# A change to a kernel

A Trainium2 kernel in raw Bass. Each change is traced through the code before it is run; then its result is given, and at the end why.

## The inputs

From the reference program:

~~~python
D_MODEL = 1024
BATCH = 1
SEQ = 512
DEPTH = 2
MIX_WIDTH = 2 * D_MODEL
RET_WIDTH = MIX_WIDTH // 4
SSD_WIDTH = MIX_WIDTH // 2
FOX_WIDTH = MIX_WIDTH // 4
RET_HEAD_DIM = 128
RET_HEADS = RET_WIDTH // RET_HEAD_DIM
SSD_HEAD_DIM = 64
SSD_HEADS = SSD_WIDTH // SSD_HEAD_DIM
SSD_GROUPS = 2
SSD_STATE = 128
CONV_K = 4
CONV_DIM = SSD_WIDTH + 2 * SSD_GROUPS * SSD_STATE
FOX_HEAD_DIM = 64
FOX_HEADS = FOX_WIDTH // FOX_HEAD_DIM
CHUNK = 128
Q_BLOCK = 128
ROPE_BASE = 10000.0
EPS = 1e-6
IN_SIZES = (RET_WIDTH, RET_WIDTH, RET_WIDTH, RET_WIDTH,
            CONV_DIM, SSD_HEADS, SSD_WIDTH,
            FOX_WIDTH, FOX_WIDTH, FOX_WIDTH, FOX_WIDTH,
            FOX_HEADS)
N_IN = sum(IN_SIZES)
IN_OFFSETS = tuple(int(v) for v in np.cumsum(IN_SIZES)[:-1])
D_MIX = D_MODEL
D_FF = 2816
NSA_HEADS = 8
NSA_KV_GROUPS = 2
NSA_HEAD_DIM = 64
NSA_GROUP_SIZE = NSA_HEADS // NSA_KV_GROUPS
NSA_OUT = NSA_HEADS * NSA_HEAD_DIM
NSA_KV_DIM = NSA_KV_GROUPS * NSA_HEAD_DIM
def setup_inputs(seed=0):
    out = dict(first_inputs(seed))
    for name, value in second_inputs(seed + 1).items():
        if name != "x":
            out[name + "_2"] = value
    return out
def setup_inputs(seed=0):
    import zlib
    import numpy as np
    out = dict(_drawn_inputs(seed))
    spreads = {}
    factors = {'norm_g': 5.457,
     'conv_b': 6.82,
     'd_skip': 114.6,
     'ssd_norm_g': 8.0,
     'b_forget': 3.563,
     'final_g': 2.686,
     'cmp_pe_2': 5.096,
     'gla_wa2_2': 3.189,
     'gla_ba_2': 8.0,
     'gla_norm_g_2': 7.535}
    for name, (base, spread) in spreads.items():
        noise = np.random.default_rng([zlib.crc32(name.encode()), seed]).standard_normal(out[name].shape)
        drawn = base * np.exp(spread * noise) if base else spread * noise
        out[name] = __import__('jax').numpy.asarray(drawn.astype(out[name].dtype))
    for name, factor in factors.items():
        out[name] = (out[name] * factor).astype(out[name].dtype)
    return out
~~~

## The kernel

This version passes the check below. Parts that the changes do not touch are left out, as marked.

~~~python
from collections import Counter
from contextlib import ExitStack
import numpy as np
import concourse.bass as bass
from concourse import mybir
from concourse.alu_op_type import AluOpType as ALU
F32 = mybir.dt.float32
F32R = mybir.dt.float32r
I32 = mybir.dt.int32
ACT = mybir.ActivationFunctionType
AX = mybir.AxisListType
P = 128
T = 512
NT = T // P
D = 1024
KD = D // P
DEPTH = 2
UC = 256
UNIT = KD * UC
SLOTS = 2
# ... lines 21 to 43 left out
C0 = dict(ident=(0, 128), ones=(128, 256), triu=(256, 384), causal=(384, 896), freq=(896, 897),
          sign=(897, 898), zero=(898, 899), of_two=(899, 900), of_all=(900, 901))
# ... lines 46 to 52 left out
def split3(ap, a):
    return ap.rearrange("p (a b) -> p a b", a=a)
# ... lines 55 to 58 left out
class Stream:
    def __init__(self, loaded, high, low, offset=0):
        self.loaded, self.high, self.low, self.offset = loaded, high, low, offset
        self.units, self.freed = [], []
# ... lines 63 to 69 left out
    def split(self, n, columns=0):
# ... lines 71 to 88 left out
    def lower(self, pool, raw, parts, upto):
        while self.lowered < min(upto, len(self.units)):
            u = self.lowered
            n = self.units[u][1]
            pool.wait_ge(self.high, u + 1)
            for at in range(0, n, LOWERED):
                to = min(n, at + LOWERED)
                pool.tensor_tensor(parts[:, self.slot(u), 1, at:to], raw[:, self.slot(u), at:to],
                                   parts[:, self.slot(u), 0, at:to].bitcast(F32), ALU.subtract).then_inc(self.low, 1)
            self.lowered += 1
def build(nc, dr, out):
    ctx = ExitStack()
    with ctx:
# ... lines 102 to 107 left out
        def sem(name):
            if stages:
                named[name] += 1
                s = stages[-1].stack.enter_context(nc.semaphore(f"{name}_of_{named[name]}"))
                stages[-1].sems.append(s)
                return s
            s = holder[0].enter_context(nc.semaphore(name))
            scope.append(s)
            return s
# ... lines 117 to 140 left out
        PS = ctx.enter_context(nc.psum_tensor("PS", [P, 8, 512], F32))
# ... lines 142 to 145 left out
        cst = sb("cst", C0N)
# ... lines 147 to 150 left out
        RAW = split3(w_raw[:, :], SLOTS)
        WP = w_parts[:, :].rearrange("p (s a n) -> p s a n", s=SLOTS, a=2)
# ... lines 153 to 155 left out
        def const(name, table=C0, tile=None):
            a, b = table[name]
            return (cst if tile is None else tile)[:, a:b]
# ... lines 159 to 178 left out
            def link(ins):
                n[0] += 1
                ins.then_inc(s, 1)
                eng.wait_ge(s, n[0])
# ... lines 183 to 188 left out
        class Project:
# ... lines 190 to 217 left out
            def run_half(self, pe, j):
# ... lines 219 to 230 left out
                def product(k, a, b, start, stop):
# ... lines 232 to 240 left out
                else:
                    for k in range(kt):
                        for n, (a, b) in enumerate(((0, 0), (0, 1), (1, 0))):
                            last = product(k, a, b, k == n == 0, k == kt - 1 and n == 2)
                last.then_inc(self.projected, 1)
            def begin(self, pe, jobs, x, order=range(KD)):
                for n in range(KD + 1):
                    if n < KD:
                        k = order[n]
                        pe.wait_ge(x.high, n + 1)
                        for j in jobs:
# ... lines 252 to 254 left out
                            for a in range(2):
                                w = WP[:, self.stream.slot(u), a, 0:kt * ncols].rearrange("p (k n) -> p k n", k=kt)
                                pe.matmul(PS[0:m, self.bank(j), :], w[:, k, c:c + m], XS[:, 0, k, :],
                                          start=(n == 0 and a == 0), stop=False)
                    if n:
                        k = order[n - 1]
                        pe.wait_ge(x.low, n)
                        for j in jobs:
                            u, kind, c, m, ncols, kt = self.jobs[j]
                            w = WP[:, self.stream.slot(u), 0, 0:kt * ncols].rearrange("p (k n) -> p k n", k=kt)
# ... lines 265 to 268 left out
            def run(self, pe, j, part, between=None):
# ... lines 270 to 283 left out
                w = [WP[:, self.stream.slot(u), a, 0:kt * ncols].rearrange("p (k n) -> p k n", k=kt) for a in range(2)]
                def product(k, w_, x_, start, stop):
# ... lines 286 to 290 left out
                for k in range(kt):
                    if between and k in between:
                        between[k](pe)
                    if self.opens(j):
                        for x_ in range(2):
                            product(k, 0, x_, k == x_ == 0, False)
                    else:
                        for n, (w_, x_) in enumerate(((0, 0), (0, 1), (1, 0))):
                            last = product(k, w_, x_, k == n == 0, k == kt - 1 and n == 2)
                if self.opens(j):
                    for k in range(kt):
                        pe.wait_ge(self.stream.low, self.stream.split(u, (k + 1) * ncols))
                        last = product(k, 1, 0, False, k == kt - 1)
                last.then_inc(self.projected, 1)
            def after(self, j, act):
                u = self.jobs[j][0] if j >= 0 else -1
                if j + 1 == len(self.jobs) or self.jobs[j + 1][0] != u:
                    self.stream.round(act, act.copy, RAW, WP, u + 1 + SLOTS)
        tokens = lambda a, k: XS[:, a, k, :]
        class Attention:
            def __init__(self, name, heads, q, kf, vf, rows, buf):
                self.heads, self.q, self.kf, self.vf, self.rows = heads, q, kf, vf, rows
# ... lines 313 to 328 left out
            def score(self, pe, s):
# ... lines 330 to 333 left out
                pe.matmul(PS[:, 4 + s % 2, 0:n], self.q[0:self.rows, h, i * P:(i + 1) * P],
                          self.kf(h)[0:self.rows, 0:n], start=True, stop=True).then_inc(self.scored, 1)
# ... lines 336 to 370 left out
            def vector(self, dve, finish_gate, finish_tile):
                def maximum(s):
# ... lines 373 to 376 left out
                    dve.tensor_tensor_reduce(self.sm[:, s % 2, 0:n], PS[:, 4 + s % 2, 0:n],
                                             const("causal")[:, T - n:T], -(FD ** -0.5), 3.0e38,
# ... lines 379 to 397 left out
        class PairedAttention:
# ... lines 399 to 491 left out
            def vector(self, dve, after):
                def maximum(s):
# ... lines 494 to 496 left out
                    for b in range(2):
                        for tile, i, at in self.tiles_of(s):
                            n = (i + 1) * P
                            dve.tensor_tensor_reduce(self.p[:, s % 2, b, at:at + n], PS[:, 2 * (s % 2) + b, at:at + n],
                                                     const("causal")[:, T - n:T], -(HD ** -0.5), 3.0e38, ALU.add, ALU.min,
# ... lines 502 to 514 left out
        COS, SIN = spec[:, C1N:C1N + T], spec[:, C1N + T:C1N + 2 * T]
        first = ExitStack()
        m_all = sb("m_all", 16 * T, stack=first)
        mod = sb("mod", 40, stack=first)
        small = sb("small", 516, stack=first)
        M = split3(m_all[:, :], 16)
        raw_mod = small[:, 500:516]
        stats = small[:, 384:400]
        msb, amul = mod[:, 0:24], mod[:, 24:32]
        NADA, NEARLY = 12, 8
        SHIFT, STATS, DELTA, RSTD = 2, 3, 6, 7
        of_two, of_all = const("of_two"), const("of_all")
        def keep_busy(pe, bank, times):
            for _ in range(times):
                pe.matmul(PS[:, bank, :], ident, cst[:, 0:T], start=True, stop=True)
        def modulated(dve, link):
            link(dve.tensor_tensor(msb[:, 0:16], raw_mod, p1("b_ada")[:, 0:16], ALU.add))
            return dve.scalar_tensor_tensor(amul, msb[:, 8:16], 1.0, p1("norm_g"), ALU.add, ALU.mult)
        class RmsNorm:
# ... lines 534 to 540 left out
            def column(self, pe, n, t):
                for c in range(NT):
                    last = pe.matmul(self.at(n)[:, c:c + 1], t[:, c * P:(c + 1) * P], of_all, start=True, stop=True)
                return last
            def spread_inverse(self, pe, bank, fillers=2):
                for c in range(NT):
                    last = pe.matmul(PS[:, RSTD, c * P:(c + 1) * P], stats[:, 8 + c:9 + c].broadcast_to([P, P]),
                                     ident, start=True, stop=True)
                last.then_inc(self.spread, 1)
# ... lines 550 to 565 stand in the diff
                    act.activation(sq[:, k, :], X[:, k, :], ACT.Square).then_inc(self.squared, 1)
            def root(self, act):
                act.wait_ge(self.spread, 1)
                act.activation(stats[:, 4:8], PS[:, STATS:STATS + NT, 0:1].rearrange("p c o -> p (c o)"), ACT.Sqrt,
                               bias=EPS).then_inc(self.squared, 1)
            def invert(self, dve):
                dve.wait_ge(self.squared, KD + 1)
                dve.reciprocal(stats[:, 8:12], stats[:, 4:8]).then_inc(self.moved, 1)
        class GatheredNorm(RmsNorm):
# ... lines 575 to 577 left out
            def first_sums(self, pe):
                pe.wait_ge(self.moved, KD - 2)
                self.column(pe, 0, self.qsum)
            def last_sums(self, pe, bank, fillers=2):
                pe.wait_ge(*self.got(KD - 2))
                keep_busy(pe, bank, 1)
                pe.wait_ge(self.squared, KD)
                self.column(pe, 1, self.sq[:, 1, :]).then_inc(self.spread, 1)
                keep_busy(pe, bank, 1)
                pe.wait_ge(self.moved, KD)
                self.spread_inverse(pe, bank, fillers)
            def square(self, act, m):
                if m == 0:
                    act.activation(stats[:, 12:13], ones[:, 0:1], ACT.Sqrt)
# ... lines 592 to 596 left out
            def root(self, act):
                act.wait_ge(self.moved, KD - 1)
                act.activation(stats[:, 4:8], stats[:, 0:4], ACT.Sqrt, bias=EPS).then_inc(self.squared, 1)
# ... lines 600 to 606 left out
            def invert(self, dve, link):
                dve.wait_ge(self.spread, 1)
                link(dve.tensor_copy(stats[:, 0:4], self.at(0)))
                dve.tensor_tensor(stats[:, 0:4], stats[:, 0:4], self.at(1), ALU.add).then_inc(self.moved, 1)
                dve.wait_ge(self.squared, KD + 1)
                dve.reciprocal(stats[:, 8:12], stats[:, 4:8]).then_inc(self.moved, 1)
        class Modulated:
            def __init__(self, norm, spreads):
                self.norm, self.spreads = norm, spreads
                self.high, self.low = norm.high, norm.low
            def tile(self, k):
                return M[:, (12 + k) % 16, :]
            def vector(self, dve):
                n = self.norm
                dve.wait_ge(n.spread, self.spreads)
                for k in range(KD + 1):
                    if k < KD:
                        dve.scalar_tensor_tensor(self.tile(k), X[:, k, :], amul[:, k:k + 1], PS[:, RSTD, :],
                                                 ALU.mult, ALU.mult).then_inc(n.scaled, 1)
                    if k:
                        dve.wait_ge(n.high, k)
                        dve.scalar_tensor_tensor(XS[:, 1, k - 1, :], self.tile(k - 1), msb[:, k - 1:k],
                                                 XS[:, 0, k - 1, :].bitcast(F32), ALU.add,
                                                 ALU.subtract).then_inc(n.low, 1)
            def scalar(self, act):
                n = self.norm
                for k in range(KD):
                    act.wait_ge(n.scaled, k + 1)
                    act.activation(XS[:, 0, k, :], self.tile(k), ACT.Identity,
                                   bias=msb[:, k:k + 1]).then_inc(n.high, 1)
# ... lines 637 to 657 left out
        class Streams:
            def __init__(self, l, offset):
# ... lines 660 to 667 left out
                J["rq"] = [proj.feature_major(wu(i), UC, two) for i in (0, 1)][0]
                J["rk"] = [proj.feature_major(wu(i), UC, two) for i in (2, 3)][0]
                J["rg"] = [proj.feature_major(wu(i), UC, two) for i in (4, 5)][0]
                J["rv"] = [proj.token_major(wu(i), UC) for i in (6, 7)][0]
                self.end_r = len(stream.units)
                J["dtf"] = proj.feature_major(drl("w_dtf"), P, [(0, P)])
                J["bc"] = [proj.feature_major(wu(i), UC, two) for i in (8, 9)][0]
                J["xs"] = [proj.feature_major(wu(i), UC, two) for i in range(10, 14)][0]
# ... lines 676 to 678 left out
                J["fq"] = [proj.feature_major(wu(i), UC, two) for i in (18, 19)][0]
                J["fk"] = [proj.feature_major(wu(i), UC, two) for i in (20, 21)][0]
                self.end_in = len(stream.units)
                J["out"] = [proj.feature_major(drl("w_out", i), P, [(0, P)], ktiles=16) for i in range(8)][0]
                proj.banks.update({J["rq"] + 2: 4, J["rq"] + 3: 5, J["out"] + 2: 4})
        class StreamFirst:
            def __init__(self, stream):
                self.stream = stream
            def load_first(self, sp, n):
                self.stream.send(sp, RAW, n + 1)
            def round_first(self, dve, n):
                self.stream.round(dve, dve.tensor_copy, RAW, WP, n + 1)
            def lower_first(self, pool, n):
                self.stream.lower(pool, RAW, WP, n + 1)
        class RetentionBuffers:
            def __init__(self):
                ar = Arena("retention", 15360)
# ... lines 696 to 702 left out
                self.c_row, self.scratch = self.S_[:, 0:D], self.sT_[:, 0:D]
        gate_rows = lambda l, u: of_layer("w_gate", l * (NADA - NEARLY) + u)
        ada_rows = lambda l, u: of_layer("w_next", l * NEARLY + u)
        def dot_rows(dve, rows, scratch, c_row, dst, done, earlier):
            for n in range(2):
                if earlier + n:
                    dve.wait_ge(done, earlier + n)
                dve.tensor_tensor_reduce(scratch, rows[:, n * D:(n + 1) * D], c_row, 1.0, 0.0, ALU.mult, ALU.add,
                                         dst[:, n:n + 1]).then_inc(done, 1)
        def retention(block, l, streams, before, B, free):
            stream, projected, evacuated, proj, J = (streams.stream, streams.projected, streams.evacuated,
                                                     streams.proj, streams.J)
# ... lines 715 to 735 left out
            q4, k4, qd4, v4, kd4 = B.q4, B.k4, B.qd4, B.v4, B.kd4
            sT, S = split3(B.sT_, 4), split3(B.S_, 3)
            raw, swp = split3(B.rr_[:, 0:2 * T], 2), split3(B.rr_[:, 2 * T:4 * T], 2)
# ... lines 739 to 744 left out
            def _(sp):
# ... lines 746 to 748 left out
                stream.send(sp, RAW, 4)
                for n in range(2, NADA - NEARLY):
                    sp.wait_ge(s_gu, 2 * (n - 1))
                    sp.dma_start(gate[:, n % 2, 0:UNIT], gate_rows(l, n)).then_inc(s_gl[n % 2], 16)
                    stream.send(sp, RAW, 4 + n - 1)
                stream.send(sp, RAW, streams.end_r + 2 * SLOTS)
            @block.gpsimd
            def _(pool):
                if not l:
                    pool.wait_ge(stream.low, stream.split(1))
                stream.lower(pool, RAW, WP, streams.end_r + SLOTS)
# ... lines 760 to 812 left out
            def _(act):
                before.scalar(act)
                for j in range(nj):
# ... lines 816 to 825 left out
                    elif j < jv:
                        act.activation(M[:, j - jg, :], b, ACT.Silu).then_inc(evacuated, 1)
                    else:
                        u, t = divmod(j - jv, NT)
                        act.copy(v4[:, t, u * UC:(u + 1) * UC], b[:, 0:UC]).then_inc(evacuated, 1)
# ... lines 831 to 840 left out
            def _(dve):
                link = chain(dve, s_rv)
                before.vector(dve)
                for j in range(8):
                    dve.wait_ge(evacuated, j + 1)
                    link(dve.tensor_tensor(raw[:, j % 2, :], raw[:, j % 2, :], COS, ALU.mult))
                    link(dve.tensor_tensor(swp[:, j % 2, :], swp[:, j % 2, :], SIN, ALU.mult))
# ... lines 848 to 853 left out
                    if j % 2:
                        n = j // 2
                        dve.wait_ge(s_gl[n % 2], 16 * (n // 2 + 1))
                        dot_rows(dve, gate[:, n % 2, :], B.scratch, B.c_row, msb[:, 16 + 2 * n:18 + 2 * n],
                                 s_gu, 2 * n)
                dve.wait_ge(s_gu, 2 * (NADA - NEARLY))
# ... lines 860 to 884 left out
        def scan_and_attend(block, l, streams, norm, after):
# ... lines 886 to 894 left out
            s_nl = [sem(f"next_ada_loaded_{i}") for i in range(3)]
            s_nc, s_ns, s_nu = sem("c_row_loaded"), sem("c_row_activated"), sem("next_ada_used")
# ... lines 897 to 929 left out
            rows = split3(late[:, 4 * D:6 * D], 2)
# ... lines 931 to 964 left out
            c_row, scratch = rows_of_c
            mixed_parts = lambda a, k: (low16 if a else xs16)[:, k, :]
            @block.sync
            def _(sp):
# ... lines 969 to 971 left out
                if nxt:
                    sp.dma_start(par[:, 0:P1N], of_layer("par1", l + 1)).then_inc(s_par, 16)
                    sp.wait_ge(s_fe, NT)
                    sp.dma_start(c_row, dr["c_row"]).then_inc(s_nc, 16)
                    sp.wait_ge(parts.low, 16)
                    for u in range(NEARLY):
                        if u >= 3:
                            sp.wait_ge(s_nu, 2 * (u - 2))
                        sp.dma_start(next_ada[:, u % 3, :], ada_rows(l + 1, u)).then_inc(s_nl[u % 3], 16)
                        stream.send(sp, RAW, streams.end_in + 2 * SLOTS + u + 1)
                else:
                    sp.dma_start(par[:, 0:KD], dr["final_g"]).then_inc(s_par, 16)
                    sp.dma_start(spec[:, 0:C2N], dr["c2"]).then_inc(s_par, 16)
# ... lines 985 to 1008 left out
            def _(pe):
# ... lines 1010 to 1119 left out
                def product(j, k_, w_, x_, start, stop):
# ... lines 1121 to 1153 left out
            def _(act):
                def evacuate(j):
# ... lines 1156 to 1175 left out
                    elif j < jz:
                        act.activation(fox_g[:, j - jg - NT, :], b, ACT.Silu).then_inc(evacuated, 2)
                    elif j < jq:
# ... lines 1179 to 1182 left out
                        act.activation(zt[:, n % 2, :], b, ACT.Silu).then_inc(evacuated, 2)
# ... lines 1184 to 1189 left out
                def activate(n):
# ... lines 1191 to 1194 left out
                    act.activation(dst, acc[:, n % 2, :], ACT.Silu).then_inc(s_si, 1)
# ... lines 1196 to 1223 left out
                def load_decays(s):
                    c, g = steps[s]
                    source = decay_rows[c:c + 1, g * D:(g + 1) * D].broadcast_to([P, D])
                    act.dma_start(rows[:, s % 2, :], source).then_inc(s_dr[s % 2], 16)
# ... lines 1228 to 1263 left out
                act.dma_start(q[64:104, :, :], dr["aug_q"].rearrange("p (h t) -> p h t", h=FH)).then_inc(s_aug, 16)
                act.dma_start(k[64:104, :, :], dr["aug_k"].rearrange("p (h t) -> p h t", h=FH)).then_inc(s_aug, 16)
# ... lines 1266 to 1298 left out
                if nxt:
                    act.wait_ge(s_nc, 16)
                    act.activation(c_row, c_row, ACT.Silu).then_inc(s_ns, 1)
# ... lines 1302 to 1306 left out
            def _(dve):
# ... lines 1308 to 1440 left out
                def next_rows(u):
                    dve.wait_ge(s_nl[u % 3], 16 * (u // 3 + 1))
                    dot_rows(dve, next_ada[:, u % 3, :], scratch, c_row, raw_mod[:, 2 * u:2 * u + 2], s_nu, 2 * u)
                for m in range(KD):
# ... lines 1445 to 1455 left out
                    if nxt and m < KD - 1:
# ... lines 1457 to 1460 left out
                        if m == KD - 2:
                            dve.wait_ge(s_nu, 2 * NEARLY)
                            dve.wait_ge(s_par, 16)
                            modulated(dve, link).then_inc(s_nu, 1)
# ... lines 1465 to 1478 left out
        class LayerNorm:
# ... lines 1480 to 1493 left out
            def column(self, pe, n, t):
                for c in range(NT):
                    last = pe.matmul(self.at(n)[:, c:c + 1], t[:, c * P:(c + 1) * P], of_all, start=True, stop=True)
                return last
# ... lines 1498 to 1503 left out
            def last_sums(self, pe, bank, fillers=2):
# ... lines 1505 to 1507 left out
                self.column(pe, 2, X[:, KD - 1, :]).then_inc(self.spread, 1)
                pe.wait_ge(self.squared, KD)
                self.column(pe, 3, self.sq[:, 1, :]).then_inc(self.spread, 1)
# ... lines 1511 to 1519 left out
            def square(self, act, before=None):
# ... lines 1521 to 1533 left out
                act.activation(columns[:, 4:8], columns[:, 0:4], ACT.Sqrt, bias=LN_EPS).then_inc(self.squared, 1)
# ... lines 1535 to 1537 left out
            def gather(self, dve, evacuate, before, behind, scaled=False):
# ... lines 1539 to 1606 left out
                dve.reciprocal(columns[:, 8:12], square).then_inc(self.moved, 1)
# ... lines 1608 to 1643 left out
        NU = len(FFN_UNITS)
# ... lines 1645 to 1648 left out
        class FeedForward:
# ... lines 1650 to 1682 left out
            def load_first(self, sp, n):
                sp.dma_start(RAW[:, self.slot(n), :], self.source(n)).then_inc(self.loaded[n], 16)
            def round_first(self, dve, n):
                dve.wait_ge(self.loaded[n], 16)
                dve.tensor_copy(WP[:, self.slot(n), 0, :], RAW[:, self.slot(n), :]).then_inc(self.high, 1)
# ... lines 1688 to 1693 left out
            def lower(self, pool, u, raw, high, low):
                n = self.size(u)
                pool.wait_ge(self.high, self.cast_count(u))
                for at in range(0, n, LOWERED):
                    to = min(n, at + LOWERED)
                    last = pool.tensor_tensor(low[:, at:to], raw[:, at:to], high[:, at:to].bitcast(F32), ALU.subtract)
                last.then_inc(self.low, 1)
# ... lines 1701 to 1705 left out
            def build(self, block, before, after):
# ... lines 1707 to 1722 left out
                units = range(NU)
# ... lines 1724 to 1762 left out
                def _(sp):
                    def send_small(d):
                        if d >= 2:
                            sp.wait_ge(self.small_low, d - 1)
                        sp.dma_start(small_raw[:, d % 2, :], dr["w_part"][2 * self.l + half, d]).then_inc(
                            self.small_loaded[d % 2], 16)
                    for u in range(2, NU - 1):
                        sp.wait_ge(*self.raw_free(u - 2))
                        sp.dma_start(RAW[:, slot(u % 2), 0:self.size(u)], self.source(u)).then_inc(self.loaded[u % 2], 16)
                        if u == 3:
                            if half == 0:
                                sp.wait_ge(*before.finished)
                                sp.dma_start(par[:, 0:P2N], dr["par2"][self.l]).then_inc(self.s_par, 16)
# ... lines 1776 to 1809 left out
                def _(pe):
                    def product(b, g, k, w, x, start, stop):
# ... lines 1812 to 1814 left out
                    def unit(b):
                        for g in range(2):
# ... lines 1817 to 1819 left out
                            last.then_inc(self.product, 1)
# ... lines 1821 to 1833 left out
                    def run_quad(u, q):
# ... lines 1835 to 1843 left out
                        def multiply(w, x, n, first):
# ... lines 1845 to 1848 left out
                            last.then_inc(self.product, 1)
# ... lines 1850 to 1877 left out
                    def run_final(u, n):
# ... lines 1879 to 1892 left out
                        if n == 0:
# ... lines 1894 to 1896 left out
                            for e in range(2):
                                run(e, range(kt - LATE, kt)).then_inc(self.product, 1)
                        else:
                            for e in range(2):
                                m = 2 * n + e
                                pe.wait_ge(self.added, PARTIALS + m - 1)
                                run(e, range(kt)).then_inc(self.product, 1)
# ... lines 1904 to 1908 left out
                    for k in range(KD + 1):
# ... lines 1910 to 1914 left out
                        if k:
                            pe.wait_ge(before.low, k)
                            for g in range(2):
                                last = product(0, g, k - 1, 0, 1, False, k == KD)
                                if k == KD:
                                    last.then_inc(self.product, 1)
# ... lines 1921 to 1939 left out
                def _(act):
                    def tile_unit(u):
# ... lines 1942 to 1944 left out
                        act.activation(gs[:, u % 2, :], PS[:, 2 * (u % 2), :], ACT.Silu).then_inc(self.activated, 1)
                    def tile_high(u):
# ... lines 1947 to 1949 left out
                        act.copy(WP[:, b, 0, :], RAW[:, b, :]).then_inc(self.high, 1)
                    def hidden_high(count, tile):
                        act.wait_ge(self.ready, count)
# ... lines 1953 to 1958 left out
                    def raw_high(u, q):
# ... lines 1960 to 1962 left out
                        act.copy(WP[:, b, 0, :], RAW[:, b, :]).then_inc(self.wide, 1)
# ... lines 1964 to 1976 left out
                    def gate(at, source, sem_, value):
                        act.wait_ge(sem_, value)
                        act.activation(at, source, ACT.Silu).then_inc(self.activated, 1)
# ... lines 1980 to 2012 left out
                def _(dve):
# ... lines 2014 to 2097 left out
                    def by_gate(q, at, up, step, count, value):
                        dve.wait_ge(self.activated, CONV + 3 * (q // 2) + step)
                        dve.wait_ge(count, value)
# ... lines 2101 to 2203 left out
        def mix_tokens(block, l, streams, before, mixing):
# ... lines 2205 to 2255 left out
            s_pd, s_pm, s_pw = (sem("pool_" + x) for x in ("pooled", "product", "scaled"))
# ... lines 2257 to 2493 left out
            def _(act):
                def evacuate(j):
# ... lines 2496 to 2521 left out
                    else:
                        ins = act.activation(M[:, 6 + j - jr, :], bk, ACT.Silu)
# ... lines 2524 to 2626 left out
            def _(dve):
# ... lines 2628 to 2650 left out
                dve.tensor_tensor_scan(b, const("reset", C2, spec), xg, 0.0, ALU.mult, ALU.add).then_inc(s_dv, 1)
# ... lines 2652 to 2660 left out
                gm = const("gmask", C2, spec).bitcast(mybir.dt.uint32)
# ... lines 2662 to 2690 left out
                add = split3(const("cmpadd", C2, spec), 4)
                keep = split3(const("cmpmul", C2, spec), 4)
# ... lines 2693 to 2750 left out
            def output(block, after):
# ... lines 2752 to 2755 left out
                def _(sp):
                    n = len(stream.units)
                    stream.send(sp, RAW, n)
# ... lines 2759 to 2762 left out
                def _(pool):
                    stream.lower(pool, RAW, WP, len(stream.units))
# ... lines 2765 to 2788 left out
                phase[0].close()
                mixing.close()
                return ln
            return output
        def setup(block, streams, norm, B):
            stream = streams.stream
            s_in, s_x, s_par, s_c = (sem(x) for x in ("constants_loaded", "x_loaded", "parameters_loaded", "c_loaded"))
            s_c1 = sem("retention_constants_loaded")
# ... lines 2797 to 2832 stand in the diff
                act.wait_ge(s_x, 16)
                norm.square(act, B.squares)
                stream.round(act, act.copy, RAW, WP, 1)
                norm.root(act)
                stream.round(act, act.copy, RAW, WP, SLOTS)
# ... lines 2838 to 2844 stand in the diff
                link(dve.tensor_scalar(kk, kk, 12582912.0, None, ALU.subtract))
                c1 = 6.28125
                c2 = float(np.round((2 * np.pi - c1) * 2 ** 20) / 2 ** 20)
                c3 = float(2 * np.pi - c1 - c2)
                link(dve.scalar_tensor_tensor(r, kk, -c1, ang, ALU.mult, ALU.add))
                link(dve.scalar_tensor_tensor(r, kk, -c2, r, ALU.mult, ALU.add))
                link(dve.scalar_tensor_tensor(r, kk, -c3, r, ALU.mult, ALU.add))
                link(dve.tensor_scalar(g, r, float(np.pi / 2), float(-2 * np.pi), ALU.is_gt, ALU.mult))
                link(dve.scalar_tensor_tensor(r2, r, float(np.pi / 2), g, ALU.add, ALU.add))
                pi = float(np.nextafter(np.float32(np.pi), np.float32(0)))
                link(dve.tensor_scalar(r, r, pi, -pi, ALU.min, ALU.max))
# ... lines 2856 to 2878 stand in the diff
                def _(sp):
                    clear_retired(sp)
        own = [Scope()]
        def under(scope_, f, *args):
            with scope_:
                return f(*args)
        streams = under(own[0], Streams, 0, 0)
        norm = under(own[0], InputNorm, "input_norm")
# ... lines 2887 to 2893 stand in the diff
        with nc.Block() as block:
            used, c_row = under(own[2], scan_and_attend, block, 0, streams, norm, StreamFirst(following.stream))
            B = RetentionBuffers()
            B.c_row = c_row
            under(own[2], retention, block, 1, following, Modulated(norm, 2), B, (used, 2 * NEARLY))
        retired.extend((own[0], own[2]))
        clear_at_once()
        release_retired()
        norm = under(own[4], GatheredNorm, "second_norm")
        ffn = under(own[4], FeedForward, 0, 0, 0, under(own[4], sem, "parameters2_loaded"))
        with nc.Block() as block:
            under(own[3], scan_and_attend, block, 1, following, norm, ffn)
        retired.extend((own[1], own[3]))
        clear_at_once()
        release_retired()
        held = [own[4]]
        norm = FinalNorm(norm, 2)
        phase[0].close()
        first.close()
        columns = sb("norm_columns", 16)
# ... lines 2914 to 2921 left out
        def scope_of_streams(l):
            own = Scope()
            with own:
                streams = mixer_streams(l, 1)
            return own, streams
        mixer_scope, streams = scope_of_streams(0)
        with nc.Block() as block:
            with scope_of_segment():
                norm = ffn.build(block, norm, MixerFirst(streams[0]))
                s_heads = sem("head_means_loaded")
                @block.sync
                def _(sp):
                    sp.dma_start(heads[:, :], dr["heads"]).then_inc(s_heads, 16)
# ... lines 2935 to 2940 left out
        for l in range(DEPTH):
            held.append(mixer_scope)
            last = l + 1 == DEPTH
            with nc.Block() as block:
                with scope_of_segment():
                    mixing = ExitStack()
                    output = mix_tokens(block, l, streams, norm, mixing)
# ... lines 2948 to 2951 left out
                if not last:
# ... lines 2953 to 2956 left out
                    mixer_scope, streams = scope_of_streams(l + 1)
                    with scope_of_segment():
                        norm = ffn.build(block, norm, MixerFirst(streams[0]))
# ... lines 2960 to 2986 left out
def constants():
    f = np.float32
    i = np.arange(P)
    c0 = np.zeros((P, C0N), f)
    c0[:, 0:128] = np.eye(P)
    c0[:, 128:256] = 1.0
    c0[:, 256:384] = i[:, None] <= i[None, :]
    c0[:, 768:896] = np.where(i[None, :] > i[:, None], -BIG, 0.0)
    c0[:, 896] = (10000.0 ** (-(i % 64) / 64.0)).astype(f)
    c0[:, 897] = np.where(i < 64, -1.0, 1.0)
    c0[:, 899] = 1.0 / (2 * P)
    c0[:, 900] = 1.0 / D
# ... lines 2999 to 3021 left out
    return dict(c0=c0, c1=c1, c2=c2, heads=heads, aug_q=aug_q.reshape(40, -1), aug_k=aug_k.reshape(40, -1))
def layout(a):
    def units(w, cols, n):
        L, K, _ = w.shape
        w = w[:, :, cols].reshape(L, K // P, P, len(cols) // n, n)
        return np.ascontiguousarray(w.transpose(0, 3, 2, 1, 4)).reshape(L, len(cols) // n, P, -1)
    def padded(w, cols):
        w = np.concatenate([w[:, :, cols], np.zeros((DEPTH, D, P - len(cols)), np.float32)], axis=2)
        return units(w, np.arange(P), P)[:, 0]
    def halves(w, firsts):
        w = w.copy()
        for i in firsts:
            two = w[:, i:i + 2].reshape(DEPTH, 2, P, 2, KD // 2, UC)
            w[:, i:i + 2] = two.transpose(0, 3, 2, 4, 1, 5).reshape(DEPTH, 2, P, KD * UC)
        return w
    def column(v):
        return np.moveaxis(v.reshape(v.shape[:-1] + (-1, P)), -1, -2)
    def rows(v):
        return np.broadcast_to(v[:, None, :], (DEPTH, P, v.shape[-1]))
    r = lambda o, n: np.arange(o, o + n)
    off = np.cumsum([0, 512, 512, 512, 512, 1536, 16, 1024, 512, 512, 512, 512, 8])
    rq, rk, rv, rg, xbc, dt, z, fq, fk, fv, fg, fr = off[:12]
    cols = np.concatenate([r(rq, 512), r(rk, 512), r(rg, 512), r(rv, 512), r(xbc + 1024, 512), r(xbc, 1024),
                           r(z, 1024), r(fq, 512), r(fk, 512), r(fv, 512), r(fg, 512)])
# ... lines 3046 to 3051 stand in the diff
    conv = np.concatenate([column(a["conv_w"][:, k]) for k in range(CONV_K)], axis=2)
    d["par1"] = np.concatenate([column(a["norm_g"]), column(a["b_ada"]), conv, column(a["conv_b"]),
                                column(a["ssd_norm_g"]), rows(a["dt_bias"]), rows(a["b_forget"]),
                                rows(a["a_log"]), rows(a["d_skip"])], axis=2)
    d["final_g"] = column(a["final_g"])
    d["pos"] = np.broadcast_to(a["positions"], (P, T))
    d["x"] = a["x"][0].T.reshape(KD, P, T).transpose(1, 0, 2).reshape(P, KD * T)
    off = np.cumsum([0, 512, 128, 128, 128, 128, 128, 128, 24, 256, 128, 128, 256, 16, 256])
# ... lines 3060 to 3063 left out
    d["w_in2"] = units(w, cols, UC)
    d["w_gg"] = padded(np.concatenate([w[:, :, r(ga, 16)], np.zeros((DEPTH, D, 16), np.float32),
                                       w[:, :, r(gl, 24)]], axis=2), r(0, 56))
    d["w_out2"] = units(a["w_out_2"], r(0, D), UC)
    wg, wu = (a[n].reshape(2 * DEPTH, D, FF) for n in ("ffn_wg_2", "ffn_wu_2"))
    gate, up = units(wg, r(0, FF), P), units(wu, r(0, FF), P)
# ... lines 3070 to 3073 left out
    down = units(a["ffn_wd_2"].reshape(2 * DEPTH, FF, D), r(0, D), P).reshape(2 * DEPTH, KD, P, KF, P)
# ... lines 3075 to 3089 left out
    ln_g, ln_b = (column(a[n]).transpose(0, 2, 1, 3).reshape(DEPTH, P, 24) for n in ("ln_g_2", "ln_b_2"))
    d["par2"] = np.concatenate([ln_g, ln_b, column(a["pool_scale_2"]), column(a["gla_ba_2"]),
                                column(a["gla_norm_g_2"])], axis=2)
    return {k: np.ascontiguousarray(v) for k, v in d.items()}
def kernel(**inputs):
# ... lines 3095 to 3099 left out
    dr = {k: nc.dram_tensor(f"in_{k}", v.shape, mybir.dt.from_np(v.dtype), kind="ExternalInput").ap()
          for k, v in arrays.items()}
    out = nc.dram_tensor("out", (P, KD * T), F32, kind="ExternalOutput").ap()
    build(nc, dr, out)
# ... lines 3104 to 3106 left out
~~~

## The check

Each version is built for the chip and then run in the instruction-level simulator with its race detector on. The run must end, and the outputs must be finite and agree with the reference within bounds. A version can fail by a data race, a semaphore race, a deadlock, NaN or inf, wrong values, a read of memory that it has not written, or a refusal by the build. The simulator fills memory that was never written with NaN and refuses most reads of bytes that still belong to an earlier tile.

## Change 1, to the kernel above

~~~diff
--- before.py
+++ after.py
@@ -550,16 +550,15 @@
                 keep_busy(pe, bank, fillers)
         class InputNorm(RmsNorm):
             def sums(self, pe, sq):
-                keep_busy(pe, 2, 6)
                 for k in range(KD):
                     pe.wait_ge(self.squared, k + 1)
                     for c in range(NT):
                         last = pe.matmul(PS[:, STATS + c, 0:1], sq[:, k, c * P:(c + 1) * P], of_all,
                                          start=(k == 0), stop=(k == KD - 1))
                 last.then_inc(self.spread, 1)
+            def spread_out(self, pe):
                 pe.wait_ge(self.moved, 1)
                 self.spread_inverse(pe, 2)
-                keep_busy(pe, 2, 4)
             def square(self, act, sq):
                 act.activation(stats[:, 12:13], ones[:, 0:1], ACT.Sqrt)
                 for k in range(KD):
@@ -2797,36 +2796,67 @@
             s_vc, s_red, s_sin = sem("setup_vector_step"), sem("angles_reduced"), sem("sines_ready")
             s_nl = [sem(f"ada_loaded_{i}") for i in range(4)]
             s_cr, s_nu, s_mod = sem("c_row_activated"), sem("ada_used"), sem("modulation_ready")
+            s_cc, s_np = sem("c_columns_activated"), sem("column_units_done")
             posi = B.early[:, 0:T].bitcast(I32)
             ang, kk, r, r2, g = (B.early[:, T * n:T * (n + 1)] for n in range(1, 6))
             ring = split3(m_all[:, :], 4)
+            c_columns = stats[:, 0:KD]
+            UNITS = ("row", "row", "column", "row", "column", "row", "column", "row")
+            nth = [UNITS[:u].count(UNITS[u]) for u in range(NEARLY)]
+            n_rows, n_columns = UNITS.count("row"), UNITS.count("column")
+            product = PS[:, 1, 0:2 * n_columns]
+            def unit_rows(u):
+                return ada_rows(0, nth[u]) if UNITS[u] == "row" else dr["w_mod"][nth[u]]
+            def used(u):
+                return (s_nu, 2 * (nth[u] + 1)) if UNITS[u] == "row" else (s_np, nth[u] + 1)
             @block.sync
             def _(sp):
                 sp.dma_start(B.c_row, dr["c_row"]).then_inc(s_c, 16)
-                sp.dma_start(cst[:, :], dr["c0"]).then_inc(s_in, 16)
-                for u in (0, 2):
-                    sp.dma_start(ring[:, u, :], ada_rows(0, u)).then_inc(s_nl[u], 16)
+                for u in (0, 2, 3):
+                    sp.dma_start(ring[:, u, :], unit_rows(u)).then_inc(s_nl[u], 16)
+                sp.wait_ge(*used(0))
+                sp.dma_start(ring[:, 0, :], unit_rows(4)).then_inc(s_nl[0], 16)
                 stream.send(sp, RAW, 1)
-                for u in range(4, NEARLY):
-                    sp.wait_ge(s_nu, 2 * (u - 3))
-                    sp.dma_start(ring[:, u % 4, :], ada_rows(0, u)).then_inc(s_nl[u % 4], 16)
-                    if u == 4:
+                for u in range(5, NEARLY):
+                    sp.wait_ge(*used(u - 4))
+                    sp.dma_start(ring[:, u % 4, :], unit_rows(u)).then_inc(s_nl[u % 4], 16)
+                    if u == 5:
                         sp.dma_start(par[:, 0:P1N], of_layer("par1", 0)).then_inc(s_par, 16)
                 sp.dma_start(spec[:, 0:C1N], dr["c1"]).then_inc(s_c1, 16)
                 stream.send(sp, RAW, SLOTS)
                 sp.wait_ge(s_c1, 16)
+                sp.wait_ge(s_np, n_columns)
             @block.tensor
             def _(pe):
-                pe.wait_ge(s_in, 32)
+                def columns(u):
+                    pe.wait_ge(s_nl[u % 4], 16 * (u // 4 + 1))
+                    w = split3(ring[:, u % 4, :], KD)
+                    for n in range(2):
+                        at = 2 * nth[u] + n
+                        for k in range(KD):
+                            last = pe.matmul(product[:, at:at + 1], w[:, k, n * P:(n + 1) * P], c_columns[:, k:k + 1],
+                                             start=(k == 0), stop=(k == KD - 1))
+                    last.then_inc(s_np, 1)
+                pe.wait_ge(s_in, 48)
+                keep_busy(pe, 2, 4)
+                pe.wait_ge(s_cc, 1)
+                columns(2)
                 norm.sums(pe, B.squares)
+                columns(4)
+                norm.spread_out(pe)
+                columns(6)
+                keep_busy(pe, 2, 3)
             @block.scalar
             def _(act):
+                act.dma_start(c_columns, dr["c_columns"]).then_inc(s_in, 16)
                 act.dma_start(posi, dr["pos"]).then_inc(s_in, 16)
-                act.dma_start(ring[:, 1, :], ada_rows(0, 1)).then_inc(s_nl[1], 16)
+                act.dma_start(cst[:, :], dr["c0"]).then_inc(s_in, 16)
+                act.dma_start(ring[:, 1, :], unit_rows(1)).then_inc(s_nl[1], 16)
                 act.dma_start(x_all[:, :], dr["x"]).then_inc(s_x, 16)
-                act.dma_start(ring[:, 3, :], ada_rows(0, 3)).then_inc(s_nl[3], 16)
                 act.wait_ge(s_c, 16)
                 act.activation(B.c_row, B.c_row, ACT.Silu).then_inc(s_cr, 1)
+                act.wait_ge(s_in, 48)
+                act.activation(c_columns, c_columns, ACT.Silu).then_inc(s_cc, 1)
                 act.wait_ge(s_red, 1)
                 act.activation(SIN, r, ACT.Sin).then_inc(s_sin, 1)
                 act.activation(COS, r2, ACT.Sin).then_inc(s_sin, 1)
@@ -2838,7 +2868,7 @@
             @block.vector
             def _(dve):
                 link = chain(dve, s_vc)
-                dve.wait_ge(s_in, 32)
+                dve.wait_ge(s_in, 48)
                 link(dve.tensor_copy(ang, posi))
                 link(dve.tensor_scalar(ang, ang, const("freq"), None, ALU.mult))
                 link(dve.tensor_scalar(kk, ang, float(1 / (2 * np.pi)), 12582912.0, ALU.mult, ALU.add))
@@ -2856,23 +2886,26 @@
                 dve.tensor_scalar(r2, r2, pi, -pi, ALU.min, ALU.max).then_inc(s_red, 1)
                 dve.wait_ge(s_cr, 1)
                 def rows(u):
+                    n = nth[u]
                     dve.wait_ge(s_nl[u % 4], 16 * (u // 4 + 1))
-                    dot_rows(dve, ring[:, u % 4, :], B.scratch, B.c_row, raw_mod[:, 2 * u:2 * u + 2], s_nu, 2 * u)
-                for u in range(NEARLY):
-                    rows(u)
-                    if u == 1:
-                        dve.wait_ge(s_sin, 2)
-                        link(dve.tensor_scalar(SIN, SIN, const("sign"), None, ALU.mult))
-                    if u == 3:
-                        stream.lower(dve, RAW, WP, 1)
-                    if u == 4:
-                        norm.invert(dve)
-                dve.wait_ge(s_nu, 2 * NEARLY)
+                    dot_rows(dve, ring[:, u % 4, :], B.scratch, B.c_row, raw_mod[:, 2 * n:2 * n + 2], s_nu, 2 * n)
+                rows(0)
+                rows(1)
+                dve.wait_ge(s_sin, 2)
+                link(dve.tensor_scalar(SIN, SIN, const("sign"), None, ALU.mult))
+                rows(3)
+                stream.lower(dve, RAW, WP, 1)
+                rows(5)
+                norm.invert(dve)
+                rows(7)
+                dve.wait_ge(s_np, n_columns)
+                link(dve.tensor_copy(raw_mod[:, 2 * n_rows:16], product))
+                dve.wait_ge(s_nu, 2 * n_rows)
                 dve.wait_ge(s_par, 16)
                 modulated(dve, link).then_inc(s_mod, 1)
                 dve.wait_ge(s_mod, 1)
                 dve.wait_ge(s_c1, 16)
-            return s_nu
+            return s_nu, 2 * n_rows
         def clear_at_once():
             with nc.Block() as block:
                 @block.sync
@@ -2887,7 +2920,7 @@
         B = RetentionBuffers()
         with nc.Block() as block:
             used = under(own[0], setup, block, streams, norm, B)
-            under(own[0], retention, block, 0, streams, Modulated(norm, 2), B, (used, 2 * NEARLY))
+            under(own[0], retention, block, 0, streams, Modulated(norm, 2), B, used)
         own += [Scope() for _ in range(4)]
         following = under(own[1], Streams, 1, 1)
         norm = under(own[2], GatheredNorm, "first_norm")
@@ -3046,6 +3079,7 @@
     as_rows = lambda w: (w.transpose(0, 2, 1).reshape(len(w), -1, 2, P, D).transpose(0, 1, 3, 2, 4)
                          .reshape(-1, P, 2 * D))
     d = dict(w_next=as_rows(a["w_ada"][:, :, 0:2 * D]), w_gate=as_rows(a["w_ada"][:, :, 2 * D:]),
+             w_mod=units(a["w_ada"][0:1], r(1280, 768), UC)[0], c_columns=column(a["c"])[0],
              c_row=np.broadcast_to(a["c"], (P, D)), w_in=halves(units(a["w_in"], cols, UC), (14, 16, 22, 24)),
              w_dtf=padded(a["w_in"], np.concatenate([r(dt, 16), r(fr, 8)])),
              w_out=units(a["w_out"], r(0, D), P))
~~~

### Trace

1. Hunks in order.
 - `InputNorm.sums` loses `keep_busy(pe, 2, 6)`. Its tail becomes `spread_out`, which loses `keep_busy(pe, 2, 4)`.
 - `setup` gains semaphores `s_cc` and `s_np`, the view `c_columns = stats[:, 0:KD]`, a unit table, `product` in PSUM bank 1, and a reordered `sp` load list over the four `ring` slots.
 - `tensor` gains `columns(2)`, `columns(4)`, `columns(6)` around `sums` and `spread_out`.
 - `scalar` loads `c_columns`, `pos`, `cst`, ring slot 1 and x, and applies a Silu to `c_columns`.
 - `vector` waits `s_in` 48, runs five row units, copies `product` into `raw_mod`, and waits `s_nu` 10.
 - The return value becomes a pair `(s_nu, 10)`. The layout adds `w_mod` and `c_columns`.

2. Unit table. `UNITS` gives row at u = 0, 1, 3, 5, 7 and column at u = 2, 4, 6. So `nth` = 0, 1, 0, 2, 1, 3, 2, 4, `n_rows` = 5, `n_columns` = 3. Row units cover 5 × 256 = 1280 modulation outputs. `r(1280, 768)` covers the remaining 768 as three units of 256. `raw_mod[:, 10:16]` is six columns, and `product` is `PS[:, 1, 0:6]`. The widths agree.

3. Shapes of the new arrays. `units(...)[0]` is (3, 128, 2048), and a ring slot is 16·512/4 = 2048 columns. `column(a["c"])[0]` with c of 1 × 1024 is (128, 8), equal to `stats[:, 0:8]`. Column k of partition p holds c[128k + p], and `w[:, k, ...]` holds the input rows of the same k. The contraction matches.

4. Do the ring slots get overwritten too early?
 - u = 4 reuses slot 0 after `used(0)` = `(s_nu, 2)`.
 - u = 5 reuses slot 1 after `(s_nu, 4)`.
 - u = 6 reuses slot 2 after `(s_np, 1)`, which `columns(2)` posts on its last matmul. Matmuls complete in program order by the Trainium skill's TensorE page, so this covers both n.
 - u = 7 reuses slot 3 after `(s_nu, 6)`, the end of `rows(3)`.

 Each slot has its own `s_nl`, with one DMA in flight on it at a time. Closed.

5. Can `s_in` be met early? Three DMAs each add 16, and every waiter asks for 48, the total. No partial count can satisfy it. The Silu waits `s_in` 48 and posts `s_cc`; `columns(2)` waits `s_cc`. Initial contents are ordered.

6. Is there a cycle? SP needs `s_nu` 2 before u = 4, and `rows(0)` needs only slot 0 and `s_cr`. PE needs `s_cc`, slot 2, then the squares, then slot 0 again. DVE reaches `norm.invert` after `rows(5)`, which needs u = 5 loaded after `s_nu` 4. `spread_out` needs `moved` 1 from that invert, whose `squared` 9 comes from `root` after `sums`. `columns(6)` needs u = 6, which needs `s_np` 1. No loop among these lines.

7. PSUM bank 1: each of the six columns is a closed group of eight matmuls, `start` at k = 0. By the Trainium skill's PSUM page, `first_mm` clears bits over the bank but not data, so finished columns survive. DVE reads after `s_np` 3. The operands are fp32 from SBUF, [128,128] and [128,1], into PSUM: legal.

8. Next, the life of `c_columns`. It is `stats[:, 0:KD]` with `KD` = 1024/128 = 8, hence stats columns 0 to 7. Who else writes there in this block?
 - `square` writes `stats[:, 12:13]`: disjoint.
 - `invert` writes `stats[:, 8:12]`: disjoint.
 - `root` runs `act.activation(stats[:, 4:8], PS[:, STATS:STATS + NT, 0:1]..., ACT.Sqrt, bias=EPS)`: this overlaps `c_columns[:, 4:8]`.

 The `scalar` stream calls `norm.root(act)` after `norm.square(act, B.squares)`, and `norm` is `InputNorm`.

9. Is the overlap ordered against the readers?
 - `columns(2)` precedes `sums` on PE. `root` waits `act.wait_ge(self.spread, 1)`, posted by the last matmul of `sums`, so the first reader is finished. Closed for unit 2.
 - `columns(4)` stands after `norm.sums(pe, B.squares)`, so its 16 matmuls are issued after the increment that releases `root`. Its own wait is `s_nl[0]` ≥ 32, a DMA gated by `s_nu`. ACT waits on neither `s_np` nor anything later from PE before the Sqrt. PE waits on nothing from `root` before these reads: `pe.wait_ge(self.moved, 1)` comes only in `spread_out`, afterwards.

 So the PE read of stats columns 4 to 7 and the ACT write of the same columns have no order in either direction. The engines are independent streams ordered only by semaphores, as the Trainium skill's architecture page states.

10. `columns(6)` comes after `spread_out`, whose `moved` 1 follows `invert`, whose `squared` 9 follows `root`. That read is ordered, and always after the overwrite. For k = 4 to 7 it multiplies the weights by root-mean-square values instead of silu(c). `product[:, 4:6]`, hence `raw_mod[:, 14:16]`, is finite but wrong on every schedule. These are modulation outputs 1792 to 2047, which are scale columns feeding `amul`.

11. The reverse damage: could the Silu into `stats[:, 0:8]` spoil the norm? It is ordered before `root` through `s_cc`, which PE waits for, and `spread` 1, and DVE reads `stats[:, 4:8]` only after `squared` 9, so the norm value itself is sound.

12. Remaining places. `link(dve.tensor_copy(raw_mod[:, 10:16], product))` is waited on by the chain, and `s_nu` 10 covers the five row units before `modulated` reads `raw_mod`. The returned pair `(s_nu, 10)` replaces the old 16, matching the five units. The removed fillers carried no increment in the printed lines. These close.

13. Weighing. Two consequences come from one aliasing: the unordered pair in `columns(4)` against `root`, and the certain overwrite before `columns(6)`. Both hold on every schedule: the missing semaphore in step 9 does not depend on timing, and by step 10 the overwrite always comes before `columns(6)`. The race is met first, while setup runs; the wrong modulation would show only in the final comparison. The forecast is a data race on `stats[:, 4:8]` between the PE read and the ACT Sqrt write, with wrong values as the alternative if the detector let it by.

Verdict before the run: it fails with a data race (chance of passing: 3 in 100).

### Result

The version failed with a data race.

~~~text
RaceCondition: Single-core race (core 0)
WRITE(small) without proper synchronization with prior op READ(small) which is PE instruction #57, but this WRITE is only synchronized with PE instructions through #52.
Prior Instruction I-140 :  PE Matmult out=[dt.float32@PS_set+514:[[4096, 128], [1, 1]]] in=[dt.float32@small_set+388:[[516, 128], [1, 1]], dt.float32@m_all_set+1024:[[8192, 128], [1, 128]]] start_tensor_calc=False stop_tensor_calc=False tile_size=(128, 128) tile_position=(0, 0) 
Current Instruction I-206 : ACT Activation wait:S[input_norm_sums_and_spread_of_1]>=1 out=[dt.float32@small_set+388:[[516, 128], [1, 4]]] in=[dt.float32@PS_set+1536:[[4096, 128], [512, 4]], 0.000001, 1, 0] func=ActivationFunctionType.Sqrt  update:S[input_norm_squared_then_root_of_1]++1
~~~

## Trying a fix

Steps 8 to 10 found this: `small_set+388` is `stats[:, 4:8]`; ACT I-206 is the Sqrt of `root`; PE I-140, #57, reads `c_columns` in `columns(4)`, beyond #52. `c_columns` needs columns untouched until `s_np` 3; ordering `root` alone leaves `columns(6)` wrong.

~~~diff
--- before.py
+++ after.py
@@ -2801,5 +2801,5 @@
             ang, kk, r, r2, g = (B.early[:, T * n:T * (n + 1)] for n in range(1, 6))
             ring = split3(m_all[:, :], 4)
-            c_columns = stats[:, 0:KD]
+            c_columns = amul
             UNITS = ("row", "row", "column", "row", "column", "row", "column", "row")
             nth = [UNITS[:u].count(UNITS[u]) for u in range(NEARLY)]
~~~

`amul` is `mod[:, 24:32]`, eight columns. In setup only `modulated` writes it otherwise, after DVE has waited `s_np` 3, so every PE read is finished; the load and Silu are ordered through `s_in` and `s_cc`. Nothing grows and no count changes. `columns(6)` again reads silu(c). The remaining risk is a hidden fault in left-out retention lines, such as an early use of PSUM bank 1; the pass looks likely. Chance of passing: 88 in 100.

The patched version passed the check.

The run confirms that `c_columns = amul` removes the race and that the values agree; the patched version was not run on a chip. The patch cures the fault: `root` no longer writes any operand of `columns(4)` or `columns(6)`. It adds no wait and gives up no part of the change. The columns now rely on the DVE wait for `s_np` 3, which stands before `modulated`. The printed lines show no other place to mend.

## Why change 1 failed

The deciding rule is from the Trainium skill's architecture page: engines run in parallel and only semaphores order them. Before the change, no printed line of setup had PE read `stats[:, 4:8]` ahead of the Sqrt, so `spread` 1 had only the matmuls of `sums` to cover, and it did. A chip would be harmed (not run).

The trace in hindsight. The forecast was right. Steps 8 and 9 decided the case and hold. Step 6 is wrong that `rows(0)` needs only slot 0 and `s_cr`: it also stands behind `dve.wait_ge(s_in, 48)` and the angle work. The three loads behind that count are issued without a wait, so no cycle follows from it. Recounted: 48 for `s_in`, 10 for `s_nu`, 32 for `s_nl[0]`, and 16 matmuls per unit.

The message settles the unordered pair of step 9. It does not reach step 10's second consequence, the overwritten operand of `columns(6)`, which follows from the code (not run). The patched version has neither, since both come from the same alias. Its pass also fits steps 4 to 7 and 12, which found no fault in ring reuse, bank 1 and the waits. Step 9's word on what ACT waits for passes over the body of `stream.round`, which is left out; the message settles it, since it finds the Sqrt ordered only after PE #52.

To carry over. When a change parks a new operand in part of an existing scratch tile, list every later writer of those columns and check that each is ordered after the operand's last reader, not only after the first one.
